# A change to a kernel

A Trainium2 kernel in Tile. Each change is traced through the code before it is run; then its result is given, and at the end why.

## The inputs

From the reference program:

~~~python
D_MODEL = 1024
BATCH = 1
SEQ = 1024
DEPTH = 1
DEC_BATCH = 8
DEC_SEQ = 16
PAST_LEN = 1024
CHUNK = 64
HEAD_DIM = 64
N_HEADS = D_MODEL // HEAD_DIM
N_HEADS_SB = N_HEADS // 2
N_HEADS_CB = N_HEADS - N_HEADS_SB
W_SB = N_HEADS_SB * HEAD_DIM
W_CB = N_HEADS_CB * HEAD_DIM
MIX_WIDTH = W_SB + W_CB
BAND_CHUNKS = 8
BAND = BAND_CHUNKS * CHUNK
REL_MAX = 128
D_FF = -(-8 * D_MODEL // (3 * 256)) * 256
PLE_DIM = 256
QBLOCK = 128
EPS = 1e-6
kernel_name = "hymba_stickbreak_chunkband_stream_step"
_drawn_inputs = setup_inputs
def setup_inputs(seed: int = 0) -> dict:
    key = jax.random.key(seed)
    ks = jax.random.split(key, 24)
    n = jax.random.normal
    f = jnp.float32
    lb = min(BAND, PAST_LEN)
    return {
        "x_prompt": n(ks[0], (BATCH, SEQ, D_MODEL), f),
        "x_sample": n(ks[1], (DEC_BATCH, DEC_SEQ, D_MODEL), f),
        "p_prompt": n(ks[2], (DEPTH, BATCH, SEQ, PLE_DIM), f),
        "p_sample": n(ks[3], (DEPTH, DEC_BATCH, DEC_SEQ, PLE_DIM), f),
        "cache_sb_k": n(ks[4], (DEPTH, DEC_BATCH, PAST_LEN, N_HEADS_SB, HEAD_DIM), f),
        "cache_sb_v": n(ks[5], (DEPTH, DEC_BATCH, PAST_LEN, N_HEADS_SB, HEAD_DIM), f),
        "cache_cb_k": n(ks[6], (DEPTH, DEC_BATCH, lb, N_HEADS_CB, HEAD_DIM), f),
        "cache_cb_v": n(ks[7], (DEPTH, DEC_BATCH, lb, N_HEADS_CB, HEAD_DIM), f),
        "g_mix": 1.0 + 0.05 * n(ks[8], (DEPTH, D_MODEL), f),
        "w_in": n(ks[9], (DEPTH, D_MODEL, 3 * MIX_WIDTH), f) * D_MODEL ** -0.5,
        "rel_table": 0.5 * n(ks[10], (DEPTH, 2 * REL_MAX + 1, N_HEADS_CB), f),
        "g_out_sb": 1.0 + 0.05 * n(ks[11], (DEPTH, W_SB), f),
        "g_out_cb": 1.0 + 0.05 * n(ks[12], (DEPTH, W_CB), f),
        "w_out": n(ks[13], (DEPTH, MIX_WIDTH, D_MODEL), f) * MIX_WIDTH ** -0.5,
        "g_ffn": 1.0 + 0.05 * n(ks[14], (DEPTH, D_MODEL), f),
        "w_gate": n(ks[15], (DEPTH, D_MODEL, D_FF), f) * D_MODEL ** -0.5,
        "w_up": n(ks[16], (DEPTH, D_MODEL, D_FF), f) * D_MODEL ** -0.5,
        "w_down": n(ks[17], (DEPTH, D_FF, D_MODEL), f) * D_FF ** -0.5,
        "g_ple": 1.0 + 0.05 * n(ks[18], (DEPTH, D_MODEL), f),
        "w_ple_gate": n(ks[19], (DEPTH, D_MODEL, D_MODEL), f) * D_MODEL ** -0.5,
        "w_ple_proj": n(ks[20], (DEPTH, PLE_DIM, D_MODEL), f) * PLE_DIM ** -0.5,
        "g_final": 1.0 + 0.05 * n(ks[21], (D_MODEL,), f),
    }
def setup_inputs(seed=0):
    import zlib
    import numpy as np
    out = dict(_drawn_inputs(seed))
    spreads = {}
    factors = {'g_ple': 21.545}
    for name, (base, spread) in spreads.items():
        noise = np.random.default_rng([zlib.crc32(name.encode()), seed]).standard_normal(out[name].shape)
        drawn = base * np.exp(spread * noise) if base else spread * noise
        out[name] = __import__('jax').numpy.asarray(drawn.astype(out[name].dtype))
    for name, factor in factors.items():
        out[name] = (out[name] * factor).astype(out[name].dtype)
    return out
~~~

## The kernel

This version passes the check below. Parts that the changes do not touch are left out, as marked.

~~~python
from contextlib import ExitStack
from itertools import zip_longest
import numpy as np
import concourse.bacc as _bacc
import concourse.bass as bass
import concourse.tile as tile
from concourse import mybir
from concourse._compat import with_exitstack
from concourse.bass_utils import run_bass_kernel_spmd as _run
from concourse.masks import make_identity
F32 = mybir.dt.float32
F32R = mybir.dt.float32r
# ... lines 13 to 17 left out
DRAM = bass.MemoryType.DRAM
P = 128
D = 1024
KT = 8
NP = 8
NT = 9
HD = 64
DFF = 2816
EPS = 1e-6
NEG = -1e30
LATE = 2
# ... lines 29 to 36 stand in the diff
    ctx: ExitStack,
    tc: tile.TileContext,
    x_prompt: bass.AP,
    x_sample: bass.AP,
    p_prompt: bass.AP,
    p_sample: bass.AP,
    cache_sb_k: bass.AP,
    cache_sb_v: bass.AP,
    cache_cb_k: bass.AP,
# ... lines 46 to 52 left out
    w_out: bass.AP,
# ... lines 54 to 72 left out
):
    nc = tc.nc
    V, A, G, T = nc.vector, nc.scalar, nc.gpsimd, nc.tensor
    cst = ctx.enter_context(tc.tile_pool(name="cst", bufs=1))
    dram = ctx.enter_context(tc.tile_pool(name="dram", bufs=1, space=DRAM))
    ident = cst.tile([P, P], F32, name="ident")
    make_identity(nc, ident)
    nhalf = cst.tile([P, 16], F32, name="nhalf")
    V.memset(nhalf, -0.5)
    g_out = cst.tile([P, KT], F32, name="g_out")
    zero = cst.tile([P, P], F32, name="zero")
    V.memset(zero, 0.0)
    x_tok = [x_prompt[0, t * P : (t + 1) * P, :] for t in range(NP)] + [x_sample.rearrange("b i d -> (b i) d")]
# ... lines 86 to 90 left out
        T.matmul(out, lhsT=ah, rhs=bh, start=start, stop=False)
        T.matmul(out, lhsT=ah, rhs=bl, start=False, stop=False)
        T.matmul(out, lhsT=al, rhs=bh, start=False, stop=stop)
# ... lines 94 to 108 left out
    def load_row(pool, src, tag):
        t_ = pool.tile([P, D], F32, name="row_" + tag, tag=tag)
        nc.sync.dma_start(t_, src.broadcast_to([P, D]))
        return t_
    class Chunks:
        def __init__(self, pool, pre, width, raws, pairs, raw_width=None):
# ... lines 115 to 117 left out
        def raw(self, src, k, n):
            r = self.pool.tile([P, self.raw_width], F32, name=self.pre + "raw", tag=self.pre + "raw", bufs=self.raws)
            v = r[:, : k * n].rearrange("p (k n) -> p k n", k=k)
            nc.sync.dma_start(v, src)
            return v
        def pair(self, k, n):
            if self.both is None:
                self.both = [self.pool.tile([P, self.pairs, self.width], F32R, name=self.pre + part) for part in ("hi", "lo")]
            self.turn = (self.turn + 1) % self.pairs
            return [t_[:, self.turn, : k * n].rearrange("p (k n) -> p k n", k=k) for t_ in self.both]
        def pairs_of(self, k):
            return [t_.rearrange("p s (k n) -> p s k n", k=k) for t_ in self.both], self.turn
        def parts(self, v, k, n, cuts, eng=None):
            h, l = self.pair(k, n)
            s = k // cuts
            for i in range(cuts):
                o = slice(i * s, (i + 1) * s)
                A.copy(h[:, o], v[:, o])
                sub(eng or G, l[:, o], v[:, o], h[:, o])
            return h, l
        def load(self, src, k, n, cuts=2):
            return self.parts(self.raw(src, k, n), k, n, cuts)
    def cols(w, c, n=256):
        return w[:, c * n : (c + 1) * n].rearrange("(k p) c -> p k c", p=P)
    class Transposed:
        def __init__(self):
            self.t = [[[None, None] for g in range(3)] for n in "hl"]
        def add(self, pool, half, name, gs=range(3)):
            for g in gs:
                for n in range(2):
                    self.t[n][g][half] = pool.tile([P, KT // 2, 384], F32R, name=f"{name}{'hl'[n]}{g}{half}")
        def rows(self, g, k):
            return [self.t[n][g][k // 4][:, k % 4] for n in range(2)]
        def tok(self, t, k):
            g, o = divmod(t, 3)
            return [v[:, o * P : (o + 1) * P] for v in self.rows(g, k)]
        def dst(self, t, half):
            g, o = divmod(t, 3)
            return [self.t[n][g][half][:, :, o * P : (o + 1) * P] for n in range(2)]
    def transposed(pst, h, hT, t):
        for half in range(2):
            dh, dl = hT.dst(t, half)
            pt = pst.tile([P, 512], F32, name="pt", tag="T")
            for j in range(4):
                c = (half * 4 + j) * P
                T.transpose(pt[:, j * P : (j + 1) * P], h[:, c : c + P], ident)
            pv = pt.rearrange("p (k n) -> p k n", k=4)
            A.copy(dh, pv)
            sub(V, dl, pv, dh)
    def normed(pool, x, g_row, t, bufs=2):
        h = pool.tile([P, D], F32, name="hrow", tag="hrow", bufs=bufs)
        ss = pool.tile([P, 1], F32, name="ss", tag="ss")
        A.activation(h, x, AF.Square, accum_out=ss)
        r = rstd_of(pool, ss, 1, 1.0 / D, "n")
        V.scalar_tensor_tensor(h, x, r[:, 0:1], g_row, op0=ALU.mult, op1=ALU.mult)
# ... lines 173 to 179 stand in the diff
    actd = [dram.tile([P, 2, NT * P], F32, name=f"act{i}") for i in range(DFF // 256)]
    actsd = [dram.tile([P, 3, 512], F32, name=f"acts{i}") for i in range(DFF // 256 - 1)]
    mixs = [dram.tile([P, 512], F32, name=f"mixs{i}") for i in range(2)]
    gated = [dram.tile([P, 4, 512], F32, name=f"gated{i}") for i in range(7)]
    kv_prompt = {(0, 1): sb_k_p, (0, 2): sb_v_p, (1, 1): cb_k_p, (1, 2): cb_v_p}
    kv_sample = {(0, 1): sb_k_s, (0, 2): sb_v_s, (1, 1): cb_k_s, (1, 2): cb_v_s}
    def qkv(ch, hT, stg, first, second):
        def parts(n, src, scale=1.0):
            both = stg.tile([P, 2, 384], F32R, name="sq", tag="sq")
            hl = [both[:, x, :n] for x in range(2)]
            if scale == 1.0:
                A.copy(hl[0], src)
                sub(V, hl[1], src, hl[0])
            else:
                A.activation(hl[0], src, AF.Copy, scale=scale)
                V.scalar_tensor_tensor(hl[1], src, scale, hl[0].bitcast(F32), op0=ALU.mult, op1=ALU.subtract)
            return [x.bitcast(F32) for x in hl]
# ... lines 197 to 199 left out
        def queries(grp, c, wts):
            wh, wl = wts
            order = [(pr, g) for pr in range(2) for g in range(3)]
            if (grp, c) == (1, 1):
                order.sort(key=lambda x: x[1])
            for pr, g in order:
                m = slice(pr * P, (pr + 1) * P)
                ps_ = ps["o"].tile([P, 384], F32, name="ps", tag="O")
                for k in range(KT):
                    mm3(ps_, wh[:, k, m], wl[:, k, m], *hT.rows(g, k), k == 0, k == KT - 1)
                transposed_out(grp, 0, c * 2 + pr, g, parts(384, ps_, (1 - 2 * grp) * HD**-0.5))
                yield
        def others(grp, w, c, wts, gs):
            wh, wl = wts
            for g in gs:
                st = stg.tile([P, 3, 256], F32, name="st", tag="st", bufs=2)
                for o in range(3):
                    ps_ = ps["o"].tile([P, 256], F32, name="ps", tag="O")
                    for k in range(KT):
                        mm3(ps_, *hT.tok(g * 3 + o, k), wh[:, k], wl[:, k], k == 0, k == KT - 1)
                    (V.tensor_copy if o % 2 else A.copy)(st[:, o], ps_)
                    yield
                if w == 1:
                    for pr in range(2):
                        pt = ps["t"].tile([P, 384], F32, name="pt", tag="T")
                        for o in range(3):
                            T.transpose(pt[:, o * P : (o + 1) * P], st[:, o, pr * P : (pr + 1) * P], ident)
                        transposed_out(grp, 1, c * 2 + pr, g, parts(384, pt))
                else:
                    for o in range(3):
                        sv = stg.tile([P, 2, 384], F32R, name="sv", tag="sq").rearrange("p a b -> p (a b)")[:, :512]
                        sv = sv.rearrange("p (h x d) -> p h x d", h=4, x=2)
# ... lines 232 to 253 left out
        def load(i, cuts=2):
            if i < len(loads):
                grp, w, c = loads[i]
                ready[loads[i]] = ch.load(cols(w_in[0], (grp * 3 + w) * 2 + c), KT, 256, cuts)
        ready[loads[0]] = first
        for i, (grp, w, c) in enumerate(loads):
# ... lines 260 to 262 left out
            if i == 0:
                for n, _ in enumerate(others(grp, w, c, wts, range(3))):
                    if n == 6:
                        ready[loads[1]] = ch.parts(second, KT, 256, 2)
                    yield
                continue
            load(i + 1)
            if w == 0:
                yield from queries(grp, c, wts)
            elif (grp, w) != (0, 2):
                yield from others(grp, w, c, wts, range(3))
            elif c == 0:
                yield from others(0, 2, 0, wts, (2,))
                yield from others(0, 2, 1, ready[0, 2, 1], (2, 0, 1))
                ch.turn = 1 - ch.turn
                load(i + 2)
                yield from others(0, 2, 0, wts, (0, 1))
    def decode(grp, ch, dk):
        nkc = (4, 2)[grp]
        ks = [("k", n, c) for n in range(8) for c in range(nkc)]
        vs = [None] * (nkc + VLAG[grp]) + [("v", n, c) for n in range(8) for c in range(nkc)]
        seq = [x for pieces in zip_longest(ks, vs) for x in pieces if x]
        raws, split = {}, {}
        def fetch(i):
            kind, n, c = seq[i]
            src = ((cache_sb_k, cache_cb_k) if kind == "k" else (cache_sb_v, cache_cb_v))[grp]
            src = src[0, n, c * 256 : (c + 1) * 256]
            raws[i] = ch.raw(src.rearrange("(n p) h d -> p n (h d)", p=P), 2, 512)
        ahead = ch.raws - 1
        for i in range(ahead):
            fetch(i)
        odd = dk.tile([P, 2], F32, name="odd")
        nc.sync.dma_start(odd, consts[:, 0:2])
        if grp == 0:
            own_place = dk.tile([P, 16], F32, name="own_place")
            nc.sync.dma_start(own_place, consts[:, 2:18])
        else:
            bias = dk.tile([P, 528], F32, name="bias")
            nc.sync.dma_start(bias, rel_new)
            A.activation(bias, bias, AF.Copy, scale=-1.0)
# ... lines 303 to 318 stand in the diff
        for t_ in qbd:
            G.memset(t_, 0.0)
        batch = [{"b": b} for b in range(8)]
        def prepare(i):
            kind, n, c = seq[i]
            st, raw = batch[n], raws.pop(i)
            b = st["b"]
            last = c == nkc - 1
            if kind == "v":
                first = [st["wn"]] if c == 0 else []
                split[i] = raw, flip(first + [st["w"][:, n * P : (n + 1) * P] for n in (2 * c, 2 * c + 1)])
                return
            if c == 0:
                q = st["q"] = qbd[n % 2]
                for half in range(2):
                    s = slice(half * 64, half * 64 + 64)
                    A.copy(q[s, :, half * 16 : half * 16 + 16], new_q[s, :, b * 16 : b * 16 + 16])
                st["w"] = dk.tile([P, nkc * 256 + 16], F32, name="wdec", tag="w", bufs=3)
                if grp == 0:
                    st["keep"] = dk.tile([P, nkc * 256 + 16], F32, name="keep", tag="keep", bufs=2)
                st["mx"] = None
            kT = dk.tile([P, 4, 272], F32, name="kT", tag="kT", bufs=AHEAD + 1)
            for m in range(2):
                pt = ps["t"].tile([P, 512], F32, name="pt", tag="T")
                for pr in range(4):
                    T.transpose(pt[:, pr * P : (pr + 1) * P], raw[:, m, pr * P : (pr + 1) * P], ident)
                (A.copy, V.tensor_copy)[m](kT[:, :, m * P : (m + 1) * P], pt.rearrange("p (k n) -> p k n", k=4))
# ... lines 346 to 348 left out
        def flip(srcs):
            pt = ps["d"].tile([P, 512], F32, name="pt", tag="T")
            for i, src in enumerate(srcs):
                T.transpose(pt[:, i * P : (i + 1) * P], src, ident)
            wt = dk.tile([P, 3, P], F32, name="wt", tag="wt", bufs=3)[:, : len(srcs)]
            A.copy(wt, pt[:, : len(srcs) * P].rearrange("p (n m) -> p n m", m=P))
            return wt
        def scores(st, c, kT, _):
            last = c == nkc - 1
            nk = 272 if last else 256
            own = slice(c * 256, c * 256 + nk)
            q, w = st["q"], st["w"][:, own]
            sc = ps["s"].tile([P, 512], F32, name="sdec", tag="S")[:, :nk]
            for pr in range(4):
                T.matmul(sc[pr * 32 : pr * 32 + 32], lhsT=q[:, pr], rhs=kT[:, pr, :nk], start=True, stop=True)
            if grp == 0:
                A.activation(w, sc, AF.Sigmoid)
                A.activation(st["keep"][:, own], sc, AF.Sigmoid, scale=-1.0)
# ... lines 367 to 371 left out
        def weights(st):
            n_old = nkc * 256
            n_all = n_old + 16
            if grp == 0:
                w, keep = st["w"], st["keep"]
# ... lines 377 to 392 left out
        def outputs(st, c, v, wt):
            blocks = [v[:, n] for n in range(2)]
            if c == 0:
                st["acc"] = ps["a"].tile([P, 2, HD], F32, name="acc", tag="A")
                blocks = [new_v] + blocks
            acc = st["acc"].rearrange("p a d -> p (a d)")
            for i, x in enumerate(blocks):
                for pr in range(4):
                    T.matmul(acc[pr * 32 : pr * 32 + 32], lhsT=wt[:, i, pr * 32 : pr * 32 + 32],
                             rhs=x[:, pr * P : (pr + 1) * P], start=(c == 0 and i == 0),
                             stop=(c == nkc - 1 and i == len(blocks) - 1))
        def finish(st):
            b, acc = st["b"], st["acc"]
            own = odd
            if st["rs"] is not None:
                own = dk.tile([P, 2], F32, name="own", tag="own", bufs=2)
                V.tensor_scalar(own, odd, st["rs"], None, op0=ALU.mult)
            ss = dk.tile([P, 1], F32, name="ssd", tag="ssd", bufs=2)
            on = dk.tile([P, 64], F32, name="on", tag="on", bufs=2)
            ow = dk.tile([P, 64], F32, name="ow", tag="ow", bufs=2)
            V.tensor_scalar(on, acc[:, 0], own[:, 0:1], None, op0=ALU.mult)
            V.scalar_tensor_tensor(on, acc[:, 1], own[:, 1:2], on, op0=ALU.mult, op1=ALU.add)
            A.activation(ow, on, AF.Square, accum_out=ss)
            r = rstd_of(dk, ss, 1, 1.0 / HD, "d")
            V.tensor_scalar(ow, on, r[:, 0:1], None, op0=ALU.mult)
            nc.sync.dma_start(mixs[grp][b * 16 : b * 16 + 16, :].rearrange("i (h d) -> h i d", h=8), ow)
        steps, at = [], 0
        for pieces in zip_longest(ks, vs):
            n = sum(x is not None for x in pieces)
            steps.append(range(at, at + n))
            at += n
        yield
        for i in steps[0]:
            prepare(i)
        for j, step in enumerate(steps):
            for i in step:
                if i + ahead < len(seq):
                    fetch(i + ahead)
            for i in steps[j + 1] if j + 1 < len(steps) else ():
                prepare(i)
            for i in step:
                kind, n, c = seq[i]
                (scores if kind == "k" else outputs)(batch[n], c, *split.pop(i))
            for i in step:
                kind, n, c = seq[i]
# ... lines 438 to 444 stand in the diff
            st = {"pr": pr, "grp": grp}
            if grp:
                st["rs"] = ap_.tile([P, 2, NP], F32, name="rsum", tag="rsum", bufs=2)
            return st
        def head(st, hh):
            grp, pr = st["grp"], st["pr"]
            hs = slice(hh * 64, hh * 64 + 64)
            (qh, ql), (kh, kl) = [[qkT[grp][w][x][pr] for x in range(2)] for w in range(2)]
            qk = ap_.tile([P, 3 * D], F32R, name="qk", tag="qk", bufs=2)
            for j, parts in enumerate(((qh, ql), (kh, kh), (kl, kl))):
                for i in range(2):
                    nc.sync.dma_start(qk[i * 64 : i * 64 + 64, j * D : (j + 1) * D].bitcast(F32), parts[i][hs, :D])
            st[hh] = dict(zip(("qq", "kkh", "kkl"), (qk[:, j * D : (j + 1) * D] for j in range(3))))
            if st["grp"] and (pr or hh or "early" in ps):
                bias(st, hh)
        def values(st, hh):
            grp, pr = st["grp"], st["pr"]
            vk = ap_.tile([P, D], F32R, name="vk", tag="vk", bufs=2)
            hc = ((pr % 2) * 2 + hh) * P
            nc.sync.dma_start(
                vk.bitcast(F32).rearrange("p (t n) -> p t n", t=NP),
                vhl[grp][pr // 2, : NP * P, hc : hc + P].rearrange("(t p) n -> p t n", p=P),
            )
# ... lines 468 to 474 stand in the diff
            if st["pr"] or hh:
                G.tensor_scalar(toep, toep, -1.0, None, op0=ALU.mult)
            else:
                A.activation(toep, toep, AF.Copy, scale=-1.0)
            G.memset(toep[0:64, 576:640], -NEG)
            G.memset(toep[64:128, 0:64], -NEG)
            st[hh]["toep"] = toep
        def scores(st, hh, t):
            grp, hd = st["grp"], st[hh]
            if grp and "toep" not in hd:
# ... lines 485 to 487 left out
            w = ap_.tile([P, (t + 1) * P], F32, name="w", tag=f"wa{t}")[:, :n]
            if not grp:
                keep = ap_.tile([P, (7, 8, 6)[t % 3] * P], F32, name="keep", tag=f"keep{t % 3}")[:, :n]
# ... lines 491 to 493 left out
            for lo, hi in ((0, cut), (cut, n)):
                if lo == hi:
                    break
                sc = ps["s"].tile([P, 512], F32, name="S", tag="S")[:, : hi - lo]
                kc = slice(kb0 * P + lo, kb0 * P + hi)
                T.matmul(sc, lhsT=hd["qq"][:, qs], rhs=hd["kkh"][:, kc], start=True, stop=False)
                T.matmul(sc, lhsT=hd["qq"][:, qs], rhs=hd["kkl"][:, kc], start=False, stop=True)
                if not grp:
                    A.activation(w[:, lo:hi], sc, AF.Sigmoid)
                    A.activation(keep[:, lo:hi], sc, AF.Sigmoid, scale=-1.0)
                else:
                    m = ap_.tile([P, 1], F32, name="mxp", tag="mxp", bufs=6)
                    V.tensor_tensor_reduce(w[:, lo:hi], sc, hd["toep"][:, 640 - n + lo : 640 - n + hi], 1.0,
                                           3e38 if mx is None else mx, ALU.add, ALU.min, accum_out=m)
                    mx = m
            if not grp:
                between(keep, ident)
                G.memset(w[:, n - 1 :], 0.0)
                kept.append(G.tensor_tensor(w[:, : n - 1], w[:, : n - 1], keep[:, 1:], op=ALU.mult))
            else:
                A.activation(w, w, AF.Exp, bias=mx, scale=-1.0, accum_out=st["rs"][:, hh, t : t + 1])
            return w
        def flip(st, hh, t, w):
# ... lines 517 to 519 left out
            base = max(0, 2 * g - 4) if grp else 0
            if t % 2 == 0:
                st["wt"] = [ap_.tile([P, 6 + g % 2 * 2, 256], F32R, name=f"wt{n}", tag=f"wta{n}{g % 2}") for n in "hl"]
            wth, wtl = st["wt"]
            nb = t + 1 - kb0
            for c0 in range(0, nb, 4):
                c1 = min(c0 + 4, nb)
                pt = ps["t"].tile([P, 512], F32, name="pt", tag="T")
                for c in range(c0, c1):
                    T.transpose(pt[:, (c - c0) * P : (c - c0 + 1) * P], w[:, c * P : (c + 1) * P], ident)
                pv = pt[:, : (c1 - c0) * P].rearrange("p (k n) -> p k n", n=P)
                ks = slice(kb0 + c0 - base, kb0 + c1 - base)
                qs = slice((t % 2) * P, (t % 2) * P + P)
                A.copy(wth[:, ks, qs], pv)
                sub(V, wtl[:, ks, qs], pv, wth[:, ks, qs])
            return st["wt"]
        def outputs(st, hh, g, wt):
            wth, wtl = wt
            grp = st["grp"]
            base = max(0, 2 * g - 4) if grp else 0
            nkb = 2 * g + 2 - base
            po = ps["t"].tile([P, 512], F32, name="po", tag="T")
            order = [2 * g] + [kb for kb in range(base, 2 * g + 2) if kb != 2 * g]
            for i, kb in enumerate(order):
                c0, c1 = 0, 256
                if kb == 2 * g + 1:
                    c0 = P
                if grp and kb == 2 * g - 4:
                    c1 = P
# ... lines 549 to 561 stand in the diff
                pt = ps["t"].tile([P, 512], F32, name="pt", tag="T")
                for t in range(4):
                    T.transpose(pt[:, t * P : (t + 1) * P], st["ob"][:, (g * 4 + t) * P : (g * 4 + t + 1) * P], ident)
                V.tensor_reduce(own[:, g * 4 : g * 4 + 4], pt.rearrange("p (t x d) -> p t d x", t=4, x=2), axis=AX.X,
                                op=ALU.add)
            sq = st["ob"][:, : NP * HD].rearrange("p (t d) -> p t d", t=NP)
            A.activation(sq, own, AF.Square)
            V.tensor_reduce(st["ss"][:, hh], sq, axis=AX.X, op=ALU.add)
        def finish(st, hh):
            p8, osb = st["grp"] * 4 + st["pr"], st["osb"]
            ss = st["ss"][:, hh]
            if st["grp"]:
                rs = st["rs"][:, hh]
                V.reciprocal(rs, rs)
                V.tensor_tensor(ss, ss, rs, op=ALU.mult)
                V.tensor_tensor(ss, ss, rs, op=ALU.mult)
                r = rstd_of(ap_, ss, NP, 1.0 / HD, "o")
                G.tensor_tensor(r, r, rs, op=ALU.mult)
            else:
# ... lines 581 to 587 stand in the diff
        def run(p8s):
            units = [(pr, hh, t) for pr in p8s for hh in range(2) for t in range(NP)]
            ws, wts = {}, {}
            for i in range(len(units) + lag + 4):
                if i < len(units):
                    pr, hh, t = units[i]
                    if t == 4:
                        values(st[pr], hh)
# ... lines 596 to 606 left out
                if 0 <= j < len(units):
                    pr, hh, t = units[j]
                    wts[j] = flip(st[pr], hh, t, ws.pop(j))
                k = j - 2
                if 0 <= k < len(units):
                    pr, hh, t = units[k]
                    wt = wts.pop(k)
# ... lines 614 to 616 left out
                if 0 <= m < len(units) and units[m][2] == NP - 1:
                    turn(st[units[m][0]], units[m][1])
                    finish(st[units[m][0]], units[m][1])
                yield
        st, done = {0: prepare(0)}, []
        head(st[0], 0)
        return run, st, done
    left, right = ExitStack(), ExitStack()
    ps = {}
    def pool(stack, name, side, bufs=1):
        return stack.enter_context(tc.tile_pool(name=name, bufs=bufs, side=side, reuse_waits="tile"))
    def banks(stack, side, **n):
        for k, m in n.items():
            ps[k] = stack.enter_context(
                tc.tile_pool(name=f"ps_{k}_{len(pool_names)}", bufs=m, space=PSUM, side=side, reuse_waits="tile")
            )
            pool_names.append(k)
    pool_names = []
    def advance(main, side, ratio, steps=None):
# ... lines 636 to 645 left out
    ch = Chunks(pool(ctx, "w1", "left"), "w", 2048, 1, 2)
# ... lines 647 to 651 left out
    hT = Transposed()
    for g in range(3):
        for half in range(2):
            hT.add(hp, half, "hT", (g,))
    all_engines = {getattr(mybir.EngineType, e) for e in ("PE", "Activation", "DVE", "Pool", "SP")}
    with tc.tile_pool(name="x1", bufs=2, side="right") as xp, tc.manual_schedule(engines=all_engines):
        xs = []
        for t in range(NT):
            xs.append(xp.tile([P, D], F32, name="x", tag="x", bufs=NT))
            nc.sync.dma_start(xs[t], x_tok[t])
            if t == 0:
                g1 = xp.tile([1, D], F32, name="g1", bufs=1)
                nc.sync.dma_start(g1, g_mix[0:1, :])
                w0 = ch.pool.tile([P, KT, 256], F32, name="wraw", tag="wraw", bufs=1)
# ... lines 666 to 669 left out
        g_row = ps["g"].tile([P, D], F32, name="g_row")
        for o in (0, 512):
            T.matmul(g_row[:, o : o + 512], lhsT=ones, rhs=g1[:, o : o + 512], start=True, stop=True)
        def row(t):
            return normed(xp, xs[t], g_row, t, 4)
        rows = [row(0)]
        w_first = ch.pair(KT, 256)
# ... lines 677 to 680 left out
        transposed(ps["t"], rows.pop(0), hT, 0)
        rows += [row(1), row(2)]
        project = qkv(ch, hT, stg, w_first, ch.raw(cols(w_in[0], 3), KT, 256))
        next(project)
        transposed(ps["t"], rows.pop(0), hT, 1)
        for t in range(2, NT):
            if t + 1 < NT:
                rows.append(row(t + 1))
            transposed(ps["t"], rows.pop(0), hT, t)
            next(project)
    start.close()
    banks(first, "left", t=2, s=1)
    advance(project, None, 0, 36 - (NT - 1))
    for i, g in enumerate((g_out_sb, g_out_cb)):
        nc.sync.dma_start(g_out[:, i * 4 : i * 4 + 4], g.rearrange("o (k p) -> p (o k)", p=P))
    dstack = ExitStack()
    banks(dstack, "right", d=2, a=1)
    dp = pool(first, "dA", "left")
    dec = decode(0, Chunks(dp, "d", 1024, RAWS, 2), dp)
    with tc.manual_schedule(engines={mybir.EngineType.PE}):
        advance(project, dec, R2, 30)
        for _ in dec:
            pass
    first.close()
    dstack.close()
    banks(left, "left", s=2, t=4)
    at = pool(left, "at", "left")
    run, pairs, done = attention(at, ps, LAG)
    att = run(range(8))
# ... lines 710 to 718 stand in the diff
        def turned(t):
            pn = pp.tile([P, 256], F32, name="pn", tag="pn")
            nc.sync.dma_start(pn, p_tok[t])
            pt = ps["t"].tile([P, 512], F32, name="pt", tag="T")
            for j in range(2):
                T.transpose(pt[:, j * P : (j + 1) * P], pn[:, j * P : (j + 1) * P], ident)
            pT = [pp.tile([P, 2, P], F32R, name=f"pT{n}", tag=f"pT{n}", bufs=PT) for n in "hl"]
            pv = pt[:, :256].rearrange("p (k n) -> p k n", k=2)
# ... lines 727 to 732 stand in the diff
            pT = nxt
            for c in range(2):
                cs = slice(c * 512, c * 512 + 512)
                ps_ = ps["s"].tile([P, 512], F32, name="pj", tag="S")
                for k in range(2):
                    mm3(ps_, pT[0][:, k], pT[1][:, k], wj[0][:, k, cs], wj[1][:, k, cs], k == 0, k == 1)
# ... lines 739 to 744 stand in the diff
    def chain(*parts):
        for p_ in parts:
            yield from p_
    def along(a, b, ratio, due):
        for _ in a:
            yield
            due += ratio
            while due >= 1.0:
                due -= 1.0
                if next(b, "end") != "end":
                    yield
        yield from b
    next(dec)
    advance(att, dec, 0, 3)
    beside = along(dec, embed(), 1.2, -3.0)
    advance(att, beside, 1.0, 40)
# ... lines 761 to 852 stand in the diff
    fstack, xstack = ExitStack(), ExitStack()
    fp = pool(fstack, "forms", "left")
    xg = pool(xstack, "xg", "left")
    ps_o = ctx.enter_context(tc.tile_pool(name="p3o", bufs=4, space=PSUM, reuse_waits="tile"))
    ps_t = ctx.enter_context(tc.tile_pool(name="p3t", bufs=4, space=PSUM, reuse_waits="tile"))
    def bank(n=512):
        return ps_o.tile([P, 512], F32, name="ps", tag="O")[:, :n]
    def tbank(n=512):
        return ps_t.tile([P, 512], F32, name="pt", tag="T")[:, :n]
# ... lines 862 to 866 left out
    def gate_up(i):
        return ch.raw(cols((w_gate, w_up)[i % 2][0], i // 2), KT, 256)
    def gate_up_parts(v, eng=None):
        return ch.parts(v, KT, 256, 4, eng)
    def part_of(w, v, half, eng):
        for i in (0, 2):
            o = slice(half * 4 + i, half * 4 + i + 2)
            A.copy(w[0][:, o], v[:, o])
            sub(eng, w[1][:, o], v[:, o], w[0][:, o])
    raw = gate_up(0)
    def four(v):
        return v.rearrange("p (k n) -> p k n", k=4)
    def fetch(t, half):
        x = xg.tile([P, 512], F32, name="x" + "ab"[half], tag="x" + "ab"[half], bufs=(4, 2)[half])
        nc.sync.dma_start(x, resid[t * P : (t + 1) * P, half * 512 : half * 512 + 512])
        xs[t, half] = x
    def lower(t, half):
        acc = bank()
        for k in range(4):
            mm3(acc, *hT.tok(t, 4 + k), w_b[half][0][:, k], w_b[half][1][:, k], k == 0, k == 3)
        x = xs[t, half]
        V.tensor_tensor(x, x, acc, op=ALU.add)
        nc.sync.dma_start(x1d[t * P : (t + 1) * P, half * 512 : half * 512 + 512], x)
    def squares_of(t, i, x):
        if not i:
            sums_of[t] = xg.tile([P, 2], F32, name="ss", tag="ss", bufs=2)
        junk = (h8[0][:, 0:4] if t == NP else T4[0][:, :, (t % 4) * P : (t % 4 + 1) * P])
        A.activation(junk, four(x), AF.Square, accum_out=sums_of[t][:, i : i + 1])
    def weighed(t):
        x = xs[t, 0]
        squares_of(t, 0, x)
        G.tensor_tensor(x, x, g_row[:, :512], op=ALU.mult)
    def normed_halves(t):
        x = [xs.pop((t, half)) for half in range(2)]
# ... lines 901 to 906 left out
        V.tensor_scalar(r, r, EPS, None, op0=ALU.add)
# ... lines 908 to 912 left out
    def spread(t, h):
        pt = [four(tbank()) for _ in range(2)]
# ... lines 915 to 918 left out
        if t < 4 or t == NP:
            dst = [[v[:, i * 4 : i * 4 + 4] for v in h8] for i in range(2)] if t == NP else [
# ... lines 921 to 929 left out
        if t < NP - 1:
            A.copy(B22[0][:, :, s], q1)
        V.tensor_tensor(t1, v, p0, op=ALU.subtract)
        V.tensor_tensor(q0, q1, v, op=ALU.subtract)
        V.tensor_tensor(v, q1, t1, op=ALU.subtract)
        if t == NP - 1:
# ... lines 936 to 938 left out
            V.tensor_tensor(p1, p1, v, op=ALU.subtract)
# ... lines 940 to 946 left out
        V.tensor_tensor(p1, p1, v, op=ALU.subtract)
# ... lines 948 to 951 left out
    def product(out, a, b, more=False):
        for k in range(4):
            for n, (x, y) in enumerate(((0, 0), (0, 1), (1, 0))):
                T.matmul(out, lhsT=a[x][:, k], rhs=b[y][:, k], start=(not more and k == 0 and n == 0),
# ... lines 956 to 958 left out
    def decoded(w, e, ks=range(KT)):
        for k in ks:
# ... lines 961 to 968 left out
    def sums(v):
        (a11, a12), (a21, a22) = [[v[:, k * 4 : k * 4 + 4, f * P : (f + 1) * P] for k in range(2)] for f in range(2)]
        s1, s2, s3, s4 = [p4.tile([P, 4, P], F32, name=f"s{i}", tag=f"s{i}", bufs=1) for i in (1, 2, 3, 4)]
        V.tensor_tensor(s1, a21, a22, op=ALU.add)
        V.tensor_tensor(s2, s1, a11, op=ALU.subtract)
        V.tensor_tensor(s3, a11, a21, op=ALU.subtract)
        V.tensor_tensor(s4, a12, s2, op=ALU.subtract)
        return s1, s2, s3, s4
    def sum_parts(i, v, eng=G):
        out = [p4.tile([P, 4, P], F32R, name=f"S{i}{n}", tag=f"S{i}{n}", bufs=1) for n in "hl"]
# ... lines 979 to 985 stand in the diff
        for i in range(NT + SKEW):
            if i == SKEW:
                planned.enter_context(tc.manual_schedule(engines={mybir.EngineType.PE}))
            j = i - SKEW
            if i + 1 < NT:
                fetch(order[i + 1], 0)
            if 0 <= j + 1 < NT:
                fetch(order[j + 1], 1)
            if i < NT:
                lower(order[i], 0)
# ... lines 996 to 999 left out
            weighed(order[j])
            lower(order[j], 1)
            if j == NT - 1:
                planned.enter_context(tc.manual_schedule(engines={mybir.EngineType.PE, mybir.EngineType.Activation, mybir.EngineType.DVE}))
            if j == NT - 2:
                w = ch.pair(KT, 256)
                part_of(w, raw, 0, V)
            if rows:
                spread(*rows.pop())
            if j == NT - 1:
                e = decoded(w, bank(256), range(4))
            rows.append((order[j], normed_halves(order[j])))
        part_of(w, raw, 1, G)
        hstack[1].close()
        p4 = pool(hstack[0], "ph4", "right", 2)
        s = sums(raw)
        S = {1: sum_parts(1, s, V)}
        a, u2 = first(w)
        spread(*rows.pop())
# ... lines 1019 to 1022 left out
    with tc.tile_pool(name="ph4b", bufs=2, side="right", reuse_waits="tile") as p4b:
        def halved(out, src, other):
            if other is not None:
                V.tensor_tensor(out, other, src, op=ALU.mult)
                return
            t_ = p4b.tile([P, 512], F32, name="tmp", tag="tmp")
            A.activation(t_, src, AF.Sigmoid)
            V.tensor_tensor(out, t_, src, op=ALU.mult)
# ... lines 1031 to 1033 left out
        for i in range(n_chunk):
# ... lines 1035 to 1043 left out
            elif up:
                wts, place = ch.pairs_of(KT)
                both = tbank().rearrange("p (s n) -> p s n", s=2)
# ... lines 1047 to 1049 left out
            if more and i:
                raw = gate_up(i + 1)
# ... lines 1052 to 1062 left out
            if not i:
                raw = gate_up(1)
# ... lines 1065 to 1075 left out
            def done(f, n, src):
# ... lines 1077 to 1096 left out
            if up:
                su = p4b.tile([P, 3, 512], F32, name="su", tag="su", bufs=1)
                def turned(sg=sg, dec8=dec8, su=su, cf=i // 2):
                    pt = tbank(256)
# ... lines 1101 to 1121 left out
        def fetch_down(d, f, keep=None):
            src = w_down[0, d * 512 : (d + 1) * 512, :].rearrange("(x f p) c -> f p x c", x=2, f=2)[f]
# ... lines 1124 to 1133 left out
        def raws(d):
# ... lines 1135 to 1146 left out
    def put(pair, i, src, eng=G):
# ... lines 1148 to 1192 left out
        V.tensor_tensor(o, o, src, op=ALU.add)
# ... lines 1194 to 1198 left out
    got = next(now)
# ... lines 1200 to 1233 left out
    for d in range(nd):
        if d:
            ahead = raws(d + 1) if d + 1 < nd else None
        if ahead is None:
# ... lines 1238 to 1240 left out
            for f in range(2):
                a_last.append(sB.tile([P, 2, NT * P], F32, name="actr", tag="actr", bufs=4)[:, 0])
                nc.sync.dma_start(a_last[f], actd[2 * nd][:, f])
        A2, W21, A1, W11, d8 = got
        got = next(now)
# ... lines 1246 to 1259 left out
        got = next(now)
# ... lines 1261 to 1272 left out
        got = next(now)
# ... lines 1274 to 1283 left out
        if ahead is not None:
            now = forms(ahead)
            got = next(now)
# ... lines 1287 to 1304 left out
        for half in range(2):
# ... lines 1306 to 1324 left out
        for half in range(2):
# ... lines 1326 to 1338 left out
        V.tensor_scalar(r, r, EPS, None, op0=ALU.add)
# ... lines 1340 to 1349 left out
    def turned_tile(h):
        pt = [four(tbank()) for _ in range(2)]
# ... lines 1352 to 1380 left out
        V.tensor_tensor(s1, v, q1, op=ALU.add)
        V.tensor_tensor(s2, s1, p0, op=ALU.subtract)
        V.tensor_tensor(v, p0, v, op=ALU.subtract)
        V.tensor_tensor(s4, p1, s2, op=ALU.subtract)
# ... lines 1385 to 1449 left out
        V.tensor_tensor(u, u, b, op=ALU.add)
# ... lines 1451 to 1453 left out
        V.tensor_tensor(u3, u, c, op=ALU.add)
# ... lines 1455 to 1465 left out
        V.tensor_tensor(u3, u3, d, op=ALU.add)
# ... lines 1467 to 1470 left out
        V.tensor_tensor(u4, u, c, op=ALU.add)
# ... lines 1472 to 1474 left out
        V.tensor_tensor(u, u, d, op=ALU.add)
# ... lines 1476 to 1483 left out
        for j, (half, f) in enumerate(terms):
# ... lines 1485 to 1531 left out
~~~

## The check

Each version is built for the chip and then run in the instruction-level simulator with its race detector on. The run must end, and the outputs must be finite and agree with the reference within bounds. A version can fail by a data race, a semaphore race, a deadlock, NaN or inf, wrong values, a read of memory that it has not written, or a refusal by the build. The simulator fills memory that was never written with NaN and refuses most reads of bytes that still belong to an earlier tile. Tile gives a tile its slot at its first write; tiles of one tag take their slots in the order in which the code first writes them, while other ready work may be reordered; a deadlock over slots is found when the kernel is built.

## Change 1, to the kernel above

~~~diff
--- before.py
+++ after.py
@@ -29,8 +29,7 @@
 SKEW = 2
 R2 = 1.2
 LAG, RAWS, PT = 5, 7, 2
-HELD = 4
-ORDER = [0, 4, 1, 5, 2, 6, 8, 3, 7]
+FIRST = 2
 VLAG, AHEAD = (2, 1), 2
 @with_exitstack
 def tile_hymba_step(
@@ -173,7 +172,7 @@
         return h
     qkT = [[[dram.tile([4, P, NT * P], F32, name=f"{nm}T{g}{n}") for n in "hl"] for nm in "qk"] for g in range(2)]
     vhl = [dram.tile([2, NT * P, 512], F32, name=f"v{g}") for g in range(2)]
-    mixp = [dram.tile([P, NP, P], F32, name=f"mixp{i}") for i in range(5)]
+    mixp = [dram.tile([P, NP, P], F32, name=f"mixp{i}") for i in range(4)]
     proj = dram.tile([NT * P, D], F32, name="proj")
     resid = dram.tile([NT * P, D], F32, name="resid")
     x1d = dram.tile([NT * P, D], F32, name="x1d")
@@ -303,16 +302,19 @@
         parts = {}
         for what in "qk":
             for x in range(2):
-                t_ = dk.tile([P, 4, P], F32, name=f"s{what}{x}", tag="slo" if x else f"s{what}", bufs=1)
+                if x and grp:
+                    t_ = ps["early"].tile([P, 512], F32, name=f"s{what}{x}", tag="pjo", bufs=2)
+                    t_ = t_.rearrange("p (c n) -> p c n", c=4)
+                else:
+                    t_ = dk.tile([P, 4, P], F32, name=f"s{what}{x}", tag="slo" if x else f"s{what}", bufs=1)
                 nc.sync.dma_start(t_, qkT[grp]["qk".index(what)][x][:, :, NP * P :].rearrange("c p n -> p c n"))
                 parts.setdefault(what, []).append(t_)
             G.tensor_tensor(parts[what][0], parts[what][0], parts[what][1], op=ALU.add)
         new_q, new_k = parts["q"][0], parts["k"][0]
-        sv = dk.tile([P, 2, 4, 2, HD], F32R, name="sv")
-        nc.sync.dma_start(sv.bitcast(F32).rearrange("p c h x d -> p c (h x d)"),
-                          vhl[grp][:, NP * P :, :].rearrange("c p n -> p c n"))
+        both = dk.tile([P, 2 * 512], F32, name="draw", tag="draw", bufs=ch.raws) if grp else dk.tile([P, 1024], F32, name="sv")
+        nc.sync.dma_start(both.rearrange("p (c n) -> p c n", c=2), vhl[grp][:, NP * P :, :].rearrange("c p n -> p c n"))
         new_v = dk.tile([P, 2, 4, HD], F32, name="nv")
-        both = sv.bitcast(F32)
+        both = both.rearrange("p (c h x d) -> p c h x d", c=2, h=4, x=2)
         G.tensor_tensor(new_v, both[:, :, :, 0, :], both[:, :, :, 1, :], op=ALU.add)
         new_v = new_v.rearrange("p c h d -> p (c h d)")
         qbd = [dk.tile([P, 4, 32], F32, name=f"qbd{i}") for i in range(2)]
@@ -438,7 +440,7 @@
                 if c == nkc - 1:
                     (weights if kind == "k" else finish)(batch[n])
             yield
-    kept, last_out = [], []
+    kept = []
     def attention(ap_, ps, lag):
         def prepare(p8):
             grp, pr = divmod(p8, 4)
@@ -468,7 +470,7 @@
             st[hh]["v"] = vk.rearrange("p (t x d) -> p t x d", t=NP, x=2)
         def bias(st, hh):
             if st["pr"] or hh:
-                toep = ap_.tile([P, (8 - hh * 2) * P], F32, name="toep", tag=f"keep{1 + hh}")[:, :640]
+                toep = ap_.tile([P, (7 - hh) * P], F32, name="toep", tag=f"keep{2 * hh}")[:, :640]
             else:
                 toep = ps["early"].tile([P, 640], F32, name="toep", tag="toep", bufs=1)
             nc.sync.dma_start(toep, rel[st["pr"] * 2 + hh])
@@ -549,13 +551,16 @@
                 vs = st[hh]["v"][:, kb].rearrange("p a d -> p (a d)")
                 dst = po[:, c0:c1]
                 T.matmul(dst, lhsT=vs, rhs=wth[:, kb - base, c0:c1], start=(i == 0), stop=False)
-                last_out[:] = [T.matmul(dst, lhsT=vs, rhs=wtl[:, kb - base, c0:c1], start=False, stop=(i == nkb - 1))]
+                T.matmul(dst, lhsT=vs, rhs=wtl[:, kb - base, c0:c1], start=False, stop=(i == nkb - 1))
             if g == 0:
                 st["ob"] = ap_.tile([P, D], F32, name="ob", tag="ob", bufs=1)
             A.copy(st["ob"][:, g * 256 : g * 256 + 256], po[:, :256])
         def turn(st, hh):
             if hh == 0:
-                st["osb"] = ap_.tile([P, NP, P], F32, name="osb", tag="osb", bufs=1)
+                if st["grp"] and st["pr"] % 2:
+                    st["osb"] = ap_.tile([P, NP * P], F32, name="osb", tag="keep1").rearrange("p (t n) -> p t n", t=NP)
+                else:
+                    st["osb"] = ap_.tile([P, NP, P], F32, name="osb", tag="osb", bufs=1)
                 st["ss"] = ap_.tile([P, 2, NP], F32, name="sso", tag="sso", bufs=2)
             own = st["osb"][:, :, hh * HD : (hh + 1) * HD]
             for g in range(2):
@@ -581,7 +586,7 @@
                 r = rstd_of(ap_, ss, NP, 1.0 / HD, "o")
             own = osb[:, :, hh * HD : (hh + 1) * HD]
             (V if p8 + hh == 8 else G).tensor_tensor(own, own, r.unsqueeze(2).broadcast_to([P, NP, HD]), op=ALU.mult)
-            if hh and p8 < 5:
+            if hh and p8 < 4:
                 nc.sync.dma_start(mixp[p8], osb)
             if hh:
                 done.append(p8)
@@ -710,9 +715,39 @@
     advance(project, att, 1.95)
     right.close()
     banks(dstack, "right", d=1, a=1)
+    hT = Transposed()
+    hT.add(pool(left, "hg", "left"), 0, "hU", (0,))
     dp = pool(dstack, "dB", "right")
     dec = decode(1, Chunks(dp, "d", 1024, RAWS - 1, 2), dp)
     pp = ps["early"] = pool(dstack, "pp", "right", 2)
+    def turn_mix(k, g, srcs, pt):
+        for o, src in enumerate(srcs):
+            T.transpose(pt[:, o * P : (o + 1) * P], src, ident)
+        h, l = hT.rows(g, k)
+        gk = g_out[:, k : k + 1]
+        A.activation(h, pt, AF.Copy, scale=gk)
+        V.scalar_tensor_tensor(l, pt, gk, h.bitcast(F32), op0=ALU.mult, op1=ALU.subtract)
+    def out_raw(grp, c):
+        return ch.raw(w_out[0, grp * 512 : grp * 512 + 512, c * 512 : (c + 1) * 512].rearrange("(k p) c -> p k c", p=P),
+                      4, 512)
+    half_weights = []
+    def first_turns():
+        r = ch.pool.tile([P, 2048], F32, name="wraw", tag="wraw", bufs=1)
+        r = r[:, : 4 * 384].rearrange("p (k t n) -> p k t n", k=4, t=3)
+        while 3 not in done:
+            yield
+        for k in range(4):
+            nc.sync.dma_start(r[:, k], mixp[k][:, :3])
+        yield
+        yield
+        for k in range(4):
+            pt = ps["t"].tile([P, 512], F32, name="pt", tag="T")[:, :384]
+            turn_mix(k, 0, [r[:, k, o] for o in range(3)], pt)
+            yield
+        half_weights.append(ch.parts(out_raw(0, 0), 4, 512, 2))
+        yield
+        yield
+        half_weights.append(out_raw(0, 1))
     def embed():
         with tc.issue_after(kept[-1].ins):
             wj = ch.load(w_ple_proj[0].rearrange("(k p) c -> p k c", p=P), 2, D)
@@ -727,6 +762,7 @@
             A.copy(pT[0], pv)
             sub(V, pT[1], pv, pT[0])
             return pT
+        beginning = first_turns()
         nxt = turned(0)
         yield
         for t in range(NT):
@@ -739,6 +775,8 @@
                 o = pp.tile([P, 512], F32, name="pjo", tag="pjo", bufs=2)
                 A.copy(o, ps_)
                 nc.sync.dma_start(proj[t * P : (t + 1) * P, cs], o)
+                if t * 2 + c >= FIRST:
+                    next(beginning, None)
                 if c == 0 and t + 1 < NT:
                     nxt = turned(t + 1)
                 yield
@@ -761,92 +799,70 @@
     for _ in beside:
         pass
     dstack.close()
-    hT = Transposed()
     hstack = [ExitStack(), ExitStack()]
-    for half in (1, 0):
-        hT.add(pool(hstack[half], f"h3{half}", "right"), half, "hU")
+    hT.add(pool(hstack[1], "h31", "right"), 1, "hU")
+    hT.add(pool(hstack[0], "h30", "right"), 0, "hU", (1, 2))
     mp = pool(dstack, "mp", "right", 2)
     banks(dstack, "right", m=2)
-    own = [at.tile([P, 7 * P], F32, name="mixs0", tag="keep0")[:, :512], mp.tile([P, 512], F32, name="mixs1", bufs=1)]
-    nc.sync.dma_start(own[0], mixs[0])
-    def sources(k, g, src):
-        return [src[:, o] for o in range(min(3, NP - g * 3))] + [own[k // 4][:, k % 4 * P : k % 4 * P + P]] * (g == 2)
+    own = mp.tile([P, 512], F32, name="mixs1", bufs=1)
     def fetch_mix(k, g):
         n = min(3, NP - g * 3)
         m = mp.tile([P, 3, P], F32, name="mixn", tag="mixn", bufs=3)
         nc.sync.dma_start(m[:, :n], mixp[k][:, g * 3 : g * 3 + n])
-        return sources(k, g, m)
-    def turn_mix(k, g, srcs):
-        pt = ps["m"].tile([P, 384], F32, name="pt", tag="M")
-        for o, src in enumerate(srcs):
-            T.transpose(pt[:, o * P : (o + 1) * P], src, ident)
-        h, l = hT.rows(g, k)
-        gk = g_out[:, k : k + 1]
-        turned_mix[:] = [A.activation(h, pt, AF.Copy, scale=gk)]
-        V.scalar_tensor_tensor(l, pt, gk, h.bitcast(F32), op0=ALU.mult, op1=ALU.subtract)
-    def mix(ks):
-        got = []
-        for k in ks:
-            for g in range(3):
-                got.append((k, g, fetch_mix(k, g)))
-                if len(got) > 2:
-                    turn_mix(*got.pop(0))
-                yield
-        for x in got:
-            turn_mix(*x)
-            yield
+        if n < 3:
+            nc.sync.dma_start(m[:, 2], mixs[0][:, k * P : (k + 1) * P])
+        return [m[:, o] for o in range(3)]
+    def mbank(n):
+        return ps["m"].tile([P, 512], F32, name="acc", tag="M")[:, :n]
     def direct(k):
         for g in range(3):
-            turn_mix(k, g, sources(k, g, pairs[k]["osb"][:, g * 3 : min(g * 3 + 3, NP)]))
+            n = min(3, NP - g * 3)
+            srcs = [pairs[k]["osb"][:, g * 3 + o] for o in range(n)] + [own[:, (k - 4) * P : (k - 3) * P]] * (3 - n)
+            turn_mix(k, g, srcs, mbank(384))
             yield
     def half_tile(t, c, wh, wl):
         cs = slice(c * 512, (c + 1) * 512)
         xs = mp.tile([P, 512], F32, name="xs", tag="xs", bufs=3)
         nc.sync.dma_start(xs, x_tok[t][:, cs])
-        acc = ps["m"].tile([P, 512], F32, name="acc", tag="M")
+        acc = mbank(512)
         for k in range(4):
             mm3(acc, *hT.tok(t, k), wh[:, k], wl[:, k], k == 0, k == 3)
         V.tensor_tensor(xs, xs, acc, op=ALU.add)
         nc.sync.dma_start(resid[t * P : (t + 1) * P, cs], xs)
     def half_out():
-        yield from mix(range(5))
-        for c in range(2):
-            wh, wl = out_weights(0, c)
-            if c:
-                held.append((wh, wl))
-            for t in ORDER if c == 0 else ORDER[:-HELD]:
-                half_tile(t, c, wh, wl)
-                yield
-    def first_done(rest):
-        for _ in range(3):
-            next(rest)
+        turns = [(k, g) for g in (1, 2) for k in range(4)]
+        got = [fetch_mix(*x) for x in turns[:3]]
+        for t in range(NT):
+            half_tile(t, 0, *half_weights[0])
             yield
-        nc.sync.dma_start(own[1], mixs[1])
-        for k in (5, 6):
+            for _ in range(2):
+                if turns:
+                    turn_mix(*turns.pop(0), got.pop(0), mbank(384))
+                    if len(turns) > 2:
+                        got.append(fetch_mix(*turns[2]))
+                    yield
+        w = ch.parts(half_weights[1], 4, 512, 2)
+        for t in range(NT):
+            half_tile(t, 1, *w)
+            yield
+    def as_done(rest):
+        yield next(rest)
+        nc.sync.dma_start(own, mixs[1])
+        for k in (4, 5, 6):
             while k not in done:
-                next(rest, None)
-                yield
+                yield next(rest, None)
+            yield next(rest, None)
             yield from direct(k)
         yield from rest
-    def out_raw(grp, c):
-        return ch.raw(w_out[0, grp * 512 : grp * 512 + 512, c * 512 : (c + 1) * 512].rearrange("(k p) c -> p k c", p=P),
-                      4, 512)
-    def out_weights(grp, c):
-        return ch.parts(out_raw(grp, c), 4, 512, 2)
-    held, turned_mix = [], []
-    side = first_done(half_out())
+    side = as_done(half_out())
     advance(att, side, 1.0)
     for _ in side:
         pass
-    with tc.issue_after(last_out[0].ins):
-        for t in ORDER[-HELD:]:
-            half_tile(t, 1, *held[0])
     for _ in direct(7):
         pass
-    w_b = [out_weights(1, 0)]
-    w_b1 = out_raw(1, 1)
-    with tc.issue_after(turned_mix[0].ins):
-        w_b.append(ch.parts(w_b1, 4, 512, 2, V))
+    def out_weights(grp, c):
+        return ch.parts(out_raw(grp, c), 4, 512, 2)
+    w_b = [out_weights(1, c) for c in range(2)]
     left.close()
     dstack.close()
     hstack[0].close()
@@ -979,7 +995,7 @@
         marks[:] = A.copy(out[0], v[i]), sub(eng, out[1], v[i], out[0])
         return out
     marks = []
-    order = ORDER
+    order = [0, 4, 1, 5, 2, 6, 8, 3, 7]
     xs, sums_of, first_half, rows = {}, {}, {}, []
     fetch(order[0], 0)
     with ExitStack() as planned:
~~~

### Trace

1. Hunks in order.
 - Constants: `HELD`, `ORDER` go; `FIRST = 2` comes.
 - `mixp` shrinks from 5 to 4 DRAM tiles.
 - `decode`: for group 1 the low q/k parts move to pool `pp`, tag `pjo`; `both` moves to tag `draw`.
 - `last_out` is dropped.
 - `toep` moves to tags `keep0`/`keep2`; odd group-1 `osb` moves to `keep1`; `mixp[p8]` is stored for p8 < 4 only.
 - New pool `hg` on the left (half 0, group 0). `turn_mix` and `out_raw` move up. `first_turns` uses `wraw`, bank tag `T` and `ch.pair`; `embed` drives it.
 - The output phase is rewritten: `half_out`, `as_done`, `direct(4)`, bank tag `M`.
 - `order` becomes a literal with the same values.

2. Decode, low parts. `ps["early"].tile(... tag="pjo", bufs=2)` needs the key at the first `next(dec)`. `decode` is a generator, and `pp = ps["early"] = pool(...)` runs before `next(dec)`. Both uses of `pjo` are [P,512] F32. The two tiles end at the `G.tensor_tensor` adds, which read SBUF only, and those are traced before any `pjo` of `embed`.

3. Decode, `both`. [P,1024] F32 is 4096 bytes, the width of the `draw` raws. `(c h x d)` is 2·4·2·64 = 1024. The DMA fills both c blocks before the add reads them.
 Can the extra tile starve the six slots? Raws 0–4 plus `both` make six. `fetch(5)` follows `prepare(0)`, which consumes raw 0. The lag is `[None] * 3`, so steps 0–2 hold only keys. At step 3 (items 3, 4), fetches 8 and 9 make raws 4–9 live: exactly six, with `both` dead after its add. From a free pool raw 9 takes a slot that is free, since `both` no longer holds one. Under strict rotation it would wait for item 4's `outputs`, which needs nothing from raw 9: items 5 and 6 were fetched before. That is a stall, not a cycle.

4. `toep` sizes: `(7 - hh) * P` under `keep{2*hh}` gives 7P in keep0 and 6P in keep2, the widths that `keep` declares. The first 640 columns are the ones used, and 640 ≤ 768. Group-0 `keep` tiles end with unit 63, before these are written in group 1. `keep1` is 8P, and `osb` needs NP·P = 8P.

5. `first_turns` must finish, or `half_weights[0]` or `half_weights[1]` is an index error. It is called at embed indices 2..17, 16 calls. Once p8 = 3 is done it needs nine calls: DMA, a pause, four turns, parts, a pause, raw. So 3 must be done by about the eighth call.
 The projection has 4·6 + 8·9 = 96 printed yields; 36 + 30 are spent, leaving 30 at ratio 1.95, about 58 attention steps, plus 3. Unit 63 finishes about eight or nine trips later, near step 72. Embed index 2 falls near the tenth `beside` step, attention step about 71; index 9 near step 84. The slack is about twelve steps. The body of `advance` is left out, so this is an estimate, with good room.

6. `wraw` has one slot. Its tiles, in order: the `wj` raw, `r`, `out_raw(0, 0)`, `out_raw(0, 1)`. Each predecessor's readers are traced first: the parts of `wj`, the transposes of `r`, the parts of the first half. The last raw waits in `wraw` until `ch.parts(half_weights[1], ...)`, and no `ch.raw` of this object stands between. Pairs: `wj` has one turn, half 0 the other; half 1 overwrites the `wj` turn after `embed` has ended. The number of turns before `gate_up` is unchanged.

7. `r[:, k]` is [P,3,128], matching `mixp[k][:, :3]`. `h, l` of group 0 half 0 live in `hg`, in the `left` stack. Readers of half 0 are `half_tile` and, for the `h` it has just written, `turn_mix`, all traced before `left.close()`; `lower` uses `hT.tok(t, 4 + k)`, half 1. The earlier `project` holds its own `hT` as a parameter, so the rebinding is harmless.

8. Space. Decode phase, per partition: w1 40,960; `at` 98,816 plus small tiles (qk 24,576, vk 8,192, wa 18,432, keep 10,752, wt 28,672, ob and osb 8,192); `hg` 12,288; `dB` about 60,400; `pp` 12,800; constants about 1,200. About 226,900. The passing output phase held w1, `at`, 73,728 of hU, 12,800 of `mp` and the constants, about 228,000. The new output phase has the same total, with 12,288 of it in `hg`. So the new decode peak stays below a total that already fitted.

9. PSUM: s=2, t=4, d=1, a=1 is eight banks, then m=2 replaces d and a. `first_turns` takes [P,512] of tag `T` and `mbank` [P,512] of `M`; 384 fp32 columns fit one 2 KiB bank, as the Trainium skill's PSUM page requires. In `turn_mix`, VectorE has one PSUM tensor input, `pt`; the other is SBUF.

10. `half_out`. Tile 0 needs group 0, done. After tiles 0 and 1 come turns of group 1, k = 0..3; after tiles 2 and 3 those of group 2. Tile 3 reads group 1 and tile 6 group 2, both already traced. `mixn` has three slots: three fetched, then one fetch after each turn. For g = 2, n = 2 and `m[:, 2]` comes from `mixs[0]` columns k·P, so all three blocks are written.

11. Lifetime of `osb`, bufs=1: p8 = 6 writes it at `turn(st, 0)`, unit 103, near trip 111. Is `direct(4)` traced earlier? The side phase starts near step 58 + 3 + 40 = 101, and p8 = 4 (unit 79) was done near 88. `as_done` takes one step, one `next(rest)`, then three `direct(4)` steps: trip about 105. `direct(5)` follows near 110; its `keep1` is wanted again by p8 = 7 near trip 127. `direct(6)` and `direct(7)` have no later writer. These close with a margin of about six trips.

12. `own` is loaded from `mixs[1]` after decode 1 is drained and before `direct(4)`. Removed `issue_after` blocks were only scheduling edges; data edges remain with Tile. Printed code no longer reads `last_out`, `turned_mix`, `held` or `ORDER`; `kept` stays for `embed`.

13. Weighing: no fault found. The riskiest access is `direct(4)` reading `pairs[4]["osb"]` before p8 = 6 takes the slot; `for k in (4, 5, 6)` with `yield from direct(k)` right at the start of the side phase closes it. Next comes the count of calls to `first_turns`. The forecast is a pass, with doubt about the hidden trip offsets.

Verdict before the run: it passes the check (chance of passing: 82 in 100).

### Result

The version passed the check.

## Why change 1 passed

A near version produced NaN or inf:

~~~text
NonfiniteError: mixp3_83 has 49152 nan elements, 100%
~~~

From that version to this one:

~~~diff
--- before.py
+++ after.py
@@ -735,4 +735,6 @@
         r = ch.pool.tile([P, 2048], F32, name="wraw", tag="wraw", bufs=1)
         r = r[:, : 4 * 384].rearrange("p (k t n) -> p k t n", k=4, t=3)
+        while 3 not in done:
+            yield
         for k in range(4):
             nc.sync.dma_start(r[:, k], mixp[k][:, :3])
~~~

The easiest break is `first_turns` reading `mixp[k][:, :3]` for k = 3. It runs inside `embed`, interleaved with attention. The store `nc.sync.dma_start(mixp[p8], osb)` is traced in attention's `finish`, just before `done.append(p8)`. Tile derives dependencies from accesses in traced order, so a load traced before the store gets no edge to it and reads an unwritten DRAM tile.

`while 3 not in done: yield` holds the loads until pair 3's store has been traced. Pairs 0 to 2 finish earlier, so that one test covers all four. `FIRST = 2` alone only picks the first `embed` index that advances `first_turns`.

The near version differs only by lacking those two lines. Its message names `mixp3` with 49152 NaN elements, 100%. The slice `[:, :3]` is 128 · 3 · 128 = 49152 elements, whereas the whole tile has 128 · 8 · 128 = 131072. The reader is likely `nc.sync.dma_start(r[:, k], mixp[k][:, :3])` at k = 3; the message names no instruction.

The deciding rule comes from the code's tracing order and from the checker's NaN fill of unwritten memory. The chip was not run.

The trace in hindsight. The forecast was right. Step 5 came nearest, but it asked only whether 3 is done early enough for `first_turns` to finish: 16 calls, nine of them from the loads on. Its own figures, unit 63 "near step 72" against embed index 2 at "about 71", were a near tie at the first call. It did not ask what an earlier read would see, and never quoted the wait. Step 13 named `direct(4)` as the riskiest access instead. The result settles that `half_weights` is filled in time and that the space of step 8 fits. Step 5 rested on the unprinted body of `advance`, step 11 on trip estimates.

To carry over. When a change moves reads of a DRAM tile into a generator interleaved with its producer, check that the producer's store is traced before the first read, by a trace-time test on the producer's progress as here or by a count of the steps; a start index such as `FIRST` orders the two only if it is late enough.
